# A change to a kernel

A Trainium2 kernel in raw Bass. Each change is traced through the code before it is run; then its result is given, and at the end why.

## The inputs

From the reference program:

~~~python
D_MODEL = 1024
BATCH = 1
SEQ = 256
DEPTH = 2
MEM_LEN = 256
ROPE_THETA = 500000.0
ROPE_FRAC = 4
LN_EPS = 1e-5
NEG_INF = -1e30
DEEPNORM_ALPHA = (2 * DEPTH) ** 0.25
DEEPNORM_BETA = (8 * DEPTH) ** -0.25
A_HEADS = 4
A_QK_DIM = D_MODEL // 32
A_V_DIM = 2 * A_QK_DIM
A_QBLK = 128
B_HEADS = 6
B_HEAD_DIM = D_MODEL // 16
B_GROUPS = ((128, 1), (512, 4), (2048, 16))
C_HEADS = 4
C_K_DIM = 3 * D_MODEL // 64
C_V_DIM = 3 * D_MODEL // 32
C_GATE_RANK = 16
C_GATE_TAU = 16.0
C_CHUNK = 16
IN_SPLITS = (
    A_HEADS * 2 * A_QK_DIM, A_HEADS * 2 * A_QK_DIM, A_HEADS * A_V_DIM,
    B_HEADS * B_HEAD_DIM, B_HEADS * B_HEAD_DIM, B_HEADS * B_HEAD_DIM,
    C_HEADS * C_K_DIM, C_HEADS * C_K_DIM, C_HEADS * C_V_DIM, C_HEADS * C_V_DIM,
    C_GATE_RANK,
)
IN_BOUNDS = tuple(int(c) for c in np.cumsum((0,) + IN_SPLITS))
IN_COLS = IN_BOUNDS[-1]
VALUE_SLOTS = (2, 5, 8)
XA_HEADS = 4
XA_HEAD_DIM = D_MODEL // XA_HEADS
N_EXPERTS = 8
TOP_K = 2
F_MOE = 7 * D_MODEL // 2
~~~

The reference program's inputs, by name, type and shape:

~~~text
x: float32 [1, 256, 1024]
mem: float32 [1, 256, 1024]
positions: int32 [1, 256]
w_in: float32 [2, 1024, 3088]
lam_q1: float32 [2, 32]
lam_k1: float32 [2, 32]
lam_q2: float32 [2, 32]
lam_k2: float32 [2, 32]
diff_norm_g: float32 [2, 64]
gla_wa2: float32 [2, 16, 192]
gla_ba: float32 [2, 192]
gla_norm_g: float32 [2, 96]
w_out: float32 [2, 1024, 1024]
ln_mix_g: float32 [2, 1024]
ln_mix_b: float32 [2, 1024]
xa_wq: float32 [2, 1024, 1024]
xa_wkv: float32 [2, 1024, 2048]
xa_wo: float32 [2, 1024, 1024]
ln_xa_g: float32 [2, 1024]
ln_xa_b: float32 [2, 1024]
ffd_w13: float32 [1, 1024, 5632]
ffd_w2: float32 [1, 2816, 1024]
moe_router: float32 [1, 1024, 8]
moe_w13: float32 [1, 8, 1024, 7168]
moe_w2: float32 [1, 8, 3584, 1024]
ln_ffn_g: float32 [2, 1024]
ln_ffn_b: float32 [2, 1024]
~~~

## The kernel

This version passes the check below. Parts that the changes do not touch are left out, as marked.

~~~python
import math
from contextlib import ExitStack
import numpy as np
import concourse.bass as bass
from concourse import mybir
F32 = mybir.dt.float32
I32 = mybir.dt.int32
F32R = mybir.dt.float32r
ALU = mybir.AluOpType
ACT = mybir.ActivationFunctionType
AX = mybir.AxisListType.X
P = 128
D = 1024
S = 256
T = S // P
KC = D // P
N = 512
DEPTH = 2
ALPHA = (2 * DEPTH) ** 0.25
EPS = 1e-5
NEG = -1e30
THETA = 500000.0
AH, AQ, AV = 4, 32, 64
BH, BD = 6, 64
CH, CK, CV, CR = 4, 48, 96, 16
# ... lines 26 to 29 left out
C_Q, C_K, C_VAL, C_G, C_RANK = 1920, 2112, 2304, 2688, 3072
IN_COLS = 3088
F_DENSE = 2816
# ... lines 33 to 38 stand in the diff
RAW_ORDER = (6, 4, 0, 1, 2, 5, 3)
HALF = KC * N // 2
IN_P, KV_P, OUT_P, Q_P, O_P = 6, 4, 2, 2, 2
MIX_PANELS = IN_P + KV_P + OUT_P + Q_P + O_P
# ... lines 43 to 46 left out
DENSE_HALVES = [(l, n, g) for l in range(DEPTH) for n in range(L1 if l == 0 else MIX_PANELS)
                for g in range(1 if n == L1 - 1 else 2)]
SPLIT_HALVES = DENSE_HALVES
HALF_AT = {name: i for i, name in enumerate(DENSE_HALVES)}
# ... lines 51 to 56 left out
def high_homes():
    homes = {}
    turn = 0
    for l, n, g in SPLIT_HALVES:
# ... lines 61 to 71 left out
        else:
            stage = (n - IN_P - KV_P) // 2
            at = 2 * ((n - IN_P - KV_P) % 2) + g
# ... lines 75 to 78 left out
HIGH_HOME = high_homes()
HIGH_BEFORE = {name: max((m for m in SPLIT_HALVES[:i] if HIGH_HOME[m] == HIGH_HOME[name]), default=None)
               for i, name in enumerate(SPLIT_HALVES)}
MOE_PAIRS = F_MOE // N
# ... lines 83 to 90 left out
LEVELS = 7
# ... lines 92 to 94 left out
def shape_constants():
    i = np.arange(P)
    q = np.arange(S).reshape(T, P).T
    k = np.arange(S)
    dist = q[:, :, None] - k[None, None, :]
    mask_a = np.where(dist >= 0, 0.0, NEG).astype(np.float32)
    times = ((dist >= 0) & (dist <= 128)).astype(np.int64)
    for dilation in (4, 16):
        times = times + ((dist >= 0) & (dist % dilation == 0))
    mask_b = np.where(times > 0, np.log(np.maximum(times, 1)), NEG).astype(np.float32)
    level = np.zeros((P, LEVELS, P // 2), np.int32)
    for v in range(LEVELS):
        half = (P // 2) >> v
        block = i // (2 * half)
        lower = (i // half) % 2 == 0
        level[:, v, :] = (block[:, None] == block[~lower][None, :]) & lower[:, None]
    square = np.stack([np.eye(P), i[:, None] < i[None, :], np.ones((P, P)),
                       np.broadcast_to(i[None, :] + 1, (P, P))], 1).astype(np.float32)
    freq = (THETA ** (-np.arange(0, 2 * ROPE, 2, dtype=np.float32) / np.float32(2 * ROPE))).astype(np.float32)
    e = np.arange(NE, dtype=np.float32)
    earlier = (e[None, :] < e[:, None]).astype(np.float32).ravel()
# ... lines 116 to 123 stand in the diff
        def sb(name, shape, dt=F32):
            return ctx.enter_context(nc.sbuf_tensor(name, shape, dt))
        def sem(name):
            return ctx.enter_context(nc.semaphore(name))
        with ExitStack() as scope:
            ring_r = scope.enter_context(nc.sbuf_tensor("ring_r", [P, RAW_SLOTS, HALF], F32R))
        ring = sb("ring", [P, RAW_SLOTS, HALF])
# ... lines 131 to 144 stand in the diff
        mv = sb("mv", [P, T, 2])
        var = sb("var", [P, 8])
# ... lines 147 to 186 left out
        with ExitStack() as scope:
# ... lines 188 to 191 left out
            memT_hi = twin("memT_r", [P, KC, S])[:, :, :]
# ... lines 193 to 195 left out
        late = sb("late", [P, 4 * KC * N])[:, :]
        xT = sb("xT", [P, KC, S])
        tr = late[:, 0:4096].rearrange("p (b s) -> p b s", b=16)
        kT = late[:, 4096:6144].rearrange("p (c s) -> p c s", c=KC)
        v_mem = late[:, 6144:8192].rearrange("p (t d) -> p t d", t=T)
        o_tok = late[:, 8192:10240].rearrange("p (t d) -> p t d", t=T)
        dec = late[:, 10240:14336].rearrange("p (v n) -> p v n", v=8)
        s4 = late[:, 14336:16384].rearrange("p (b i k) -> p b i k", b=2, i=4)
        hg = dec[:, 0:4, :].rearrange("p (b t) n -> p b t n", b=2)
        x_hi = xT_r[:, :, :]
        x_lo = late_r[:, 0:2048].rearrange("p (c s) -> p c s", c=KC)
# ... lines 207 to 213 stand in the diff
        h = sb("h", [P, T, IN_COLS])
        hflat = h[:, :, :].rearrange("p t n -> p (t n)")
        h_hi = h_r[:, :, :].rearrange("p t n -> p (t n)")[:, 0:F_DENSE // P * S].rearrange("p (c s) -> p c s", s=S)
        h_lo = late_r[:, 2048:2048 + F_DENSE // P * S].rearrange("p (c s) -> p c s", s=S)
# ... lines 218 to 224 left out
        high = {"spare": ring_r[:, RAW_SLOTS - 1, :], "ring": ring_r[:, DENSE_SLOTS, :], "o_tok": late_r[:, 8192:10240], "dec_late": late_r[:, 12288:14336],
                "qk": qk_r[:, :, :, :].rearrange("p m n s -> p (m n s)"), "tr": late_r[:, 2048:4096],
                "dec_early": late_r[:, 10240:12288], "keys": late_r[:, 4096:6144], "v_mem": late_r[:, 6144:8192],
                "probs": late_r[:, 14336:16384], "xT": xT_r[:, :, :].rearrange("p c s -> p (c s)")}
        high_split = {"h_qk": h_r[:, :, A_Q:B_VAL].rearrange("p t (s n) -> p s t n", s=2)[:, :, :, 0:N],
# ... lines 230 to 244 stand in the diff
        angr = sb("angr", [P, 2, T, ROPE])
        trig = sb("trig", [P, 2, T, ROPE])
        rt = s4[:, 0, :, 0:T * 24 * 4].rearrange("p n (t k) -> p n t k", t=T)
        wr_split = sb("wr_split", [P, 2, KC, CR], F32R)
# ... lines 249 to 251 left out
        zz = dec[:, 0:3, 0:T * CH * CK]
        oa_sq = decay_sum[:, :, :, :].rearrange("p b t s -> p (b t s)").rearrange("p (t n) -> p t n", t=T)
        lamp = sb("lamp", [P, 2, AQ])
        lams = sb("lams", [P, 4])
        nmax = sb("nmax", [P, 2, 4])
# ... lines 257 to 264 stand in the diff
        ln_in = sem("ln_in")
        dense_in = [sem(f"dense_in{s}") for s in range(DENSE_SLOTS)]
        dense_used = sem("dense_used")
        dense_hi, dense_lo = sem("dense_hi"), sem("dense_lo")
# ... lines 269 to 272 left out
        tp_taken = [sem(f"tp_taken{b}") for b in range(4)]
# ... lines 274 to 322 left out
        y_half, y_high, y_split = sem("y_half"), sem("y_high"), sem("y_split")
        scattered = [sem(f"scattered{b}") for b in range(2)]
# ... lines 325 to 343 stand in the diff
            def cols(w, c0, width=N):
                return w.rearrange("(c p) n -> p c n", p=P)[:, :, c0:c0 + width]
            for w, count in ((a["w_in"][l], IN_P), (a["xa_wkv"][l], KV_P), (a["w_out"][l], OUT_P),
# ... lines 347 to 356 left out
        def dense_src(l, n, g):
            src = w_panel(l, n)
            c = 2 if n >= L1 - W2_P else 4
            return src[:, c * g:c * (g + 1), :]
# ... lines 361 to 363 left out
        def raw_half(l, n, g):
            return dense_view(ring[:, HALF_AT[l, n, g] % DENSE_SLOTS, :], l, n, g)
# ... lines 366 to 391 left out
        def wait_used(engine, index):
# ... lines 393 to 398 left out
            elif IN_P <= n < IN_P + KV_P:
                engine.wait_ge(kv_psum, 2 * KV_P * l + 2 * (n - IN_P) + 2)
# ... lines 401 to 405 left out
        def cross_bank(t, i):
            return ps[:, 4 + 2 * t + i // 2, i % 2 * S:(i % 2 + 1) * S]
        sent = nc.dram_tensor("sent_rows", (NE + EXTRA + 1, P, D), F32).ap()
        xg, y_out = x[:, 0, :], x[:, 1, :]
# ... lines 410 to 442 stand in the diff
                    sp.dma_start(sent[n], a["zeros"]).then_inc(rows_in if n else rows_stored, 16)
            def load_rows(i):
                sp.dma_start(xg, sent[i]).then_inc(rows_in, 16)
            def load_ln(k):
                l, s = divmod(k, 3)
                g, b = (("ln_mix_g", "ln_mix_b"), ("ln_xa_g", "ln_xa_b"), ("ln_ffn_g", "ln_ffn_b"))[s]
                if k:
                    sp.wait_ge(ln_done, T * k)
                for n, w in enumerate((g, b)):
                    sp.dma_start(ln_gb[:, n, :], a[w][l:l + 1, :].to_broadcast([P, D])).then_inc(ln_in, 16)
            def dense(l, n):
                for g in range(1 if n == L1 - 1 else 2):
                    at = HALF_AT[l, n, g]
                    if at == 0:
                        continue
                    if at >= DENSE_SLOTS:
                        wait_used(sp, at - DENSE_SLOTS)
# ... lines 460 to 483 stand in the diff
                if q < 4 * MOE_PAIRS:
# ... lines 485 to 491 left out
                sp.dma_start(slot, src).then_inc(raw_in[q % RAW_SLOTS], 16)
            def item_halves(i, e, first=0):
                for q in range(first, ITEM_HALVES):
                    if first and q == first + 6:
                        load_ln(5)
                    sp.wait_ge(lo_ready, ITEM_HALVES * i + (q - RAW_SLOTS + 1))
                    item_half(q, i, e)
                    if first and q == 34:
                        sp.wait_ge(rows_moved, 16 * 2 * T)
                        sp.wait_ge(acc_init, 1)
# ... lines 502 to 504 left out
                    if not first and q == 14:
                        sp.wait_ge(y_high, 2 * i)
                        sp.dma_start(sent[i], y_out).then_inc(rows_stored, 16)
            for q, slot in enumerate(RAW_ORDER):
                if slot < DENSE_SLOTS:
                    wait_used(sp, max(i for i in range(len(DENSE_HALVES)) if i % DENSE_SLOTS == slot))
                elif slot == DENSE_SLOTS:
                    wait_used(sp, max(HALF_AT[name] for name in SPLIT_HALVES if HIGH_HOME[name] == "ring"))
                else:
                    sp.wait_ge(gla_out, T * DEPTH)
# ... lines 515 to 518 left out
            sp.wait_ge(table_ready, 1)
# ... lines 520 to 524 left out
            for m, (t, at) in enumerate(((0, slice(0, D)), (1, slice(0, N)), (1, slice(N, D)))):
                sp.wait_ge(ln_done, T * 5 + m + 1)
                sp.dma_start(out[0].rearrange("(t p) d -> p t d", p=P)[:, t, at], acc[:, t, at]).then_inc(out_done, 16)
            sp.wait_ge(out_done, 16 * 3)
        @block.gpsimd
        def _(pool):
# ... lines 531 to 539 left out
            def send_rows():
                pool.wait_ge(rows_in, CLEARED)
                pool.wait_ge(rows_stored, 16)
                pool.wait_ge(ln_done, T * (3 * DEPTH - 1))
# ... lines 544 to 572 left out
        def _(act):
# ... lines 574 to 578 left out
            def take(l, n, t, dst, signal):
# ... lines 580 to 582 left out
                act.copy(dst, ps[:, b, :]).then_inc(signal, 1)
                act.wait_ge(signal, signal_count[signal.name] + 1)
# ... lines 585 to 587 left out
            def turn(m, dst, tiles=range(T)):
                for t in tiles:
                    b = 2 * t
                    act.wait_ge(tp_ready[b], m + 1)
# ... lines 592 to 602 stand in the diff
                    k = dense_splits[0]
                    name = SPLIT_HALVES[k]
                    at = HALF_AT[name]
# ... lines 606 to 611 stand in the diff
                act.wait_ge(kv_psum, 2 * KV_P * l + i + 1)
                act.copy(piece_out(i), ps[:, piece_bank(i), :]).then_inc(kv_act, 1)
            for n, (dst, src) in enumerate((
                (pos_i[:, :], a["positions"][0].rearrange("(t p) -> p t", p=P)),
                (rows[:, :], a["rows"]),
            )):
                act.dma_start(dst, src, allow_slow_non_contiguous=(n == 0)).then_inc(pos_in, 16)
            def first_high():
                act.wait_ge(first_in, 16)
                act.copy(high_half(*SPLIT_HALVES[0])[:, 0:2, :], raw_half(*SPLIT_HALVES[0])[:, 0:2, :]).then_inc(first_hi, 1)
            def rest_high():
# ... lines 623 to 638 stand in the diff
            for l in range(DEPTH):
                for n in range(IN_P):
                    take(l, n, 0, h[:, 0, n * N:(n + 1) * N], h_act)
                    if l == 1 and n == 0:
                        turn_split(TURN["x3", l - 1], (1,))
# ... lines 644 to 650 stand in the diff
                            act.wait_ge(rope_done, l + 1)
                        split_high(2)
# ... lines 653 to 659 stand in the diff
                        act.copy(rankT, ps[0:CR, 4, 0:S]).then_inc(rankT_sb, 1)
# ... lines 661 to 667 left out
                    if n == 4:
                        split_high(1)
                        act.wait_ge(decT_psum, l + 1)
                        act.copy(tr[:, 14:16, :], ps[:, 6, :].rearrange("p (b s) -> p b s", b=2)).then_inc(decT_sb, 1)
                        act.wait_ge(h_dve, IN_P * l + 5)
# ... lines 673 to 676 left out
                        act.mul(cpad[:, :, 0:CH, 0:CK], h[:, :, C_Q:C_K].rearrange("p t (h k) -> p t h k", h=CH),
                                CK ** -0.5).then_inc(cqk_ready, 1)
                        act.copy(cpad[:, :, CH:2 * CH, 0:CK],
                                 h[:, :, C_K:C_VAL].rearrange("p t (h k) -> p t h k", h=CH)).then_inc(cqk_ready, 1)
# ... lines 681 to 697 left out
                for u in range(UNITS):
                    if u == 4:
                        act.wait_ge(pv_done, UNITS * l + 4)
                        act.copy(o_tok[:, :, 0:S], ps[:, 0, :].rearrange("p (t n) -> p t n", t=T)).then_inc(oa_taken, 1)
# ... lines 702 to 879 left out
        def _(dve):
# ... lines 881 to 886 left out
            def take(l, n, t, dst, signal):
# ... lines 888 to 890 left out
                dve.tensor_copy(dst, ps[:, b, :]).then_inc(signal, 1)
                signal_count[signal.name] += 1
                dve.wait_ge(signal, signal_count[signal.name])
                dve.sem_inc(acc_taken[b], 1)
            def turn(m, dst, tiles=range(T)):
                for t in tiles:
                    b = 2 * t + 1
                    dve.wait_ge(tp_ready[b], m + 1)
                    dve.tensor_copy(dst[:, 4:8, t * P:(t + 1) * P],
                                    ps[:, 4 + b, :].rearrange("p (c s) -> p c s", c=4)).then_inc(tp_taken[b], 1)
# ... lines 901 to 903 left out
            def layer_norm(k, xx, t, of_squares=None, parts=1):
# ... lines 905 to 915 left out
                for m in range(parts):
                    at = slice(m * D // parts, (m + 1) * D // parts)
                    done(dve.scalar_tensor_tensor(xx[:, at], xx[:, at], rstd[:, t:t + 1], ln_gb[:, 1, at], ALU.mult, ALU.add))
                    dve.sem_inc(ln_done, 1)
            def residual(l, n0, n, t):
# ... lines 921 to 924 left out
                done(dve.scalar_tensor_tensor(xs, xs, ALPHA, ps[:, b, :], ALU.mult, ALU.add))
# ... lines 926 to 940 stand in the diff
                    name = SPLIT_HALVES[k]
                    dve.wait_ge(dense_hi, k + 1)
                    dve.tensor_tensor(as_high(low_half(*name), *name), as_high(raw_half(*name), *name),
                                      high_half(*name).bitcast(F32), ALU.subtract).then_inc(dense_lo, 1)
                    dense_splits[0] += 1
            def low(q, i):
                dve.wait_ge(hi_ready, ITEM_HALVES * i + (q + 1))
                dve.tensor_tensor(w_lo[:, q % SPLIT_SLOTS, :], ring[:, RAW_ORDER[q % RAW_SLOTS], :],
                                  w_hi[:, q % SPLIT_SLOTS, :].bitcast(F32), ALU.subtract).then_inc(lo_ready, 1)
# ... lines 950 to 962 stand in the diff
            done(dve.tensor_tensor(ang[:, 0, :, :], pos[:, :].unsqueeze(2).to_broadcast([P, T, ROPE]),
                                   freq.unsqueeze(1).to_broadcast([P, T, ROPE]), ALU.mult))
            done(dve.tensor_scalar(ang[:, 1, :, :], ang[:, 0, :, :], 1.0 / (2 * math.pi), MAGIC, ALU.mult, ALU.add))
            done(dve.tensor_scalar(ang[:, 1, :, :], ang[:, 1, :, :], MAGIC, None, ALU.subtract))
# ... lines 967 to 988 left out
            def level_exponents(v):
                half = (P // 2) >> v
                sums_v = decay_sum[:, :, :, :].rearrange("p a t s -> p (a t s)").rearrange("p (n w) -> p n w", w=2 * half)
                into = dec[:, v, :].rearrange("p (n w) -> p n w", w=2 * half)
# ... lines 993 to 1000 left out
            for l in range(DEPTH):
                lam_init = 0.8 - 0.6 * math.exp(-0.3 * l)
                for n in range(IN_P):
                    if l == 1 and n == 0:
                        layer_norm(2, x, 1)
                        split_low(1)
# ... lines 1007 to 1013 stand in the diff
                        dve.wait_ge(wr_high, l + 1)
                        dve.tensor_tensor(wr_lo, w_rank[:, l, :, :], wr_hi.bitcast(F32), ALU.subtract).then_inc(wr_ready, 1)
                    if n < IN_P - 2:
# ... lines 1017 to 1019 left out
                    if l == 0 and n == 1:
                        dve.wait_ge(const_in, 16 * CONSTS)
# ... lines 1022 to 1027 left out
                    if n == 2:
                        dve.wait_ge(h_act, IN_P * l + 3)
# ... lines 1030 to 1157 left out
                def combine(s):
# ... lines 1159 to 1163 left out
                    else:
# ... lines 1165 to 1167 left out
                        for hp in range(2):
                            into = st[:, hp].rearrange("p b (n w) -> p b n w", n=n)[:, :, :, half:]
# ... lines 1170 to 1193 left out
                for t in range(T):
# ... lines 1195 to 1198 left out
                    oc = o_tok[:, t, S + BH * BD:D]
                    done(dve.tensor_tensor(oc, oc, h[:, t, C_G:C_RANK], ALU.mult))
                    dve.sem_inc(mixed, 1)
                turn_split(TURN["mix", l], (0,))
                split_low(1)
# ... lines 1204 to 1209 stand in the diff
                layer_norm(3 * l, x, 0)
                residual(l, out_p, 0, 1)
                turn_split(TURN["x1", l], (0,))
# ... lines 1213 to 1265 left out
                else:
# ... lines 1267 to 1276 left out
                    def scale(t, g):
                        at = slice(g * N, (g + 1) * N)
# ... lines 1279 to 1297 left out
                    def first_select(t, signal):
# ... lines 1299 to 1301 left out
                        dve.tensor_scalar(sel[:, t, :], place, slot[:, t, 0:1], None, ALU.is_equal).then_inc(signal, 1)
# ... lines 1303 to 1321 left out
                if l == 0:
                    for n in range(FFN_CHUNKS + 1):
# ... lines 1324 to 1341 left out
                        if n >= 1:
                            m = n - 1
                            c = min(4, F_DENSE // P - 4 * m)
                            for t in range(T):
                                at = (slice(None), slice(4 * m, 4 * m + c), slice(t * P, (t + 1) * P))
                                dve.wait_ge(h_split, 2 * m + t + 1)
                                dve.tensor_tensor(h_lo[at],
                                                  ps[:, 4 + 2 * (m % 2) + t, 0:c * P].rearrange("p (c s) -> p c s", c=c),
                                                  h_hi[at].bitcast(F32), ALU.subtract).then_inc(hT_sb[t], 1)
# ... lines 1351 to 1357 stand in the diff
                        done(ins)
                    dve.sem_inc(router_scaled, 1)
# ... lines 1360 to 1370 left out
                    dve.wait_ge(gb_psum, 1)
# ... lines 1372 to 1377 left out
            def misc_low(j, i, hi, lo, split, count):
                b = j % 2
                dve.wait_ge(split, count)
                dve.tensor_tensor(lo, ps[:, 6 + b, :].rearrange("p (c s) -> p c s", c=4), hi.bitcast(F32),
                                  ALU.subtract).then_inc(misc_taken[b], 1)
# ... lines 1383 to 1516 left out
        def _(pe):
            def turn_tile(m, src, t):
                for g in range(2):
                    b = 2 * t + g
                    if m:
                        pe.wait_ge(tp_taken[b], m)
                    for c in range(4):
                        k = 4 * g + c
                        ins = pe.transpose(ps[:, 4 + b, c * P:(c + 1) * P], src[:, t, k * P:(k + 1) * P], ident)
                    ins.then_inc(tp_ready[b], 1)
            def turned(m, t):
                for b in (2 * t, 2 * t + 1):
                    pe.wait_ge(tp_taken[b], m + 1)
# ... lines 1530 to 1537 left out
            STEPS = 24
            def gemm(l, n, tiles=range(T), steps=range(STEPS)):
                u = acc_use(l, n)
                _, _, w = w_panel(l, n).shape
                for t in tiles:
                    b = 2 * (u % 2) + t
                    if u >= 2 and steps[0] == 0:
                        pe.wait_ge(acc_taken[b], u // 2)
                    for step in steps:
                        g, m, c = step // 12, step // 4 % 3, step % 4
                        if t == 0 and c == 0:
                            part_ready(l, n, g, m)
                        p, q = HI_LO[m]
                        k = 4 * g + c
                        if p == 1 and MIX_PANELS - O_P <= n < MIX_PANELS:
                            lhs = xa_lo[t][:, k, :]
                        else:
                            lhs = (x_hi, x_lo)[p][:, k, t * P:(t + 1) * P]
                        weights = low_half(l, n, g)[:, c, :] if q else high_chunk(l, n, g, c)
                        ins = pe.matmul(ps[:, b, 0:w], lhs, weights, start=(step == 0), stop=(step == STEPS - 1))
                        if t == T - 1 and step == 11:
                            ins.then_inc(dense_used, 1)
                    if steps[-1] == STEPS - 1:
                        ins.then_inc(acc_ready[b], 1)
# ... lines 1562 to 1564 left out
            def piece(l, i, chunks=range(KC)):
# ... lines 1566 to 1575 left out
                for step in chunks:
                    if n < 2:
                        block, c0 = divmod(step, 4)
                        parts = (2 * c0, 2 * c0 + 1)
                    else:
                        parts = (step,)
                    for k in parts:
                        g, c = divmod(k, 4)
                        if c == 0 and t == 0 and (n >= 2 or block == 0):
                            pe.wait_ge(dense_lo, SPLIT_AT[l, IN_P + n, g] + 1)
# ... lines 1586 to 1600 left out
            def keep_warm(count):
                warm = above[:, 0, :, :, :].rearrange("p t e f -> p (t e f)")
                for _ in range(count):
# ... lines 1604 to 1627 stand in the diff
                    gemm(l, 0, (0,))
                    gemm(l, 1, (0,), range(16))
                    pe.wait_ge(ln_done, T * 3 * l)
                    turn_tile(TURN["x3", l - 1], x, 1)
# ... lines 1632 to 1644 stand in the diff
                        ins = pe.matmul(ps[0:CR, 4, 0:S], (wr_hi, wr_lo)[q][:, k, :], (x_hi, x_lo)[p][:, k, :],
                                        start=(m == 0 and k == 0), stop=(m == 2 and k == KC - 1))
                ins.then_inc(rankT_psum, 1)
# ... lines 1648 to 1655 stand in the diff
                                    start=True, stop=True)
# ... lines 1657 to 1775 left out
                for s in range(GSTEPS):
# ... lines 1777 to 1782 left out
                    if s == 0:
                        for pair in range(2):
                            for t in range(T):
                                b = 2 * pair + t
                                at = slice(t * P, (t + 1) * P)
# ... lines 1788 to 1791 left out
                    elif s <= LEVELS:
                        for b in range(4):
                            at, up = slice(b * P, (b + 1) * P), slice(b * (P // 2), (b + 1) * (P // 2))
# ... lines 1795 to 1967 left out
                else:
# ... lines 1969 to 1977 left out
                    def router(t, g):
# ... lines 1979 to 1984 left out
                    def rank(t):
                        pe.wait_ge(chosen_ready, t + 1)
                        at = ps[:, 5 - t, 0:NE]
# ... lines 1988 to 2074 left out
            def item(i, first=False, final=False):
                for q in range(4 * MOE_PAIRS):
# ... lines 2077 to 2084 left out
                    chunks = [(k, k == 0, k == KC - 1) for k in range(4 * r, 4 * r + 4)]
                    products(i, q, 2 * (n % 2) + g, xe_hi, xe_lo, chunks, slice(0, N)).then_inc(half_used, 1)
                    if q % 4 == 3 and n >= 1:
                        turn_item(n - 1, i, n - 1)
                def second(q, g):
                    chunks = [(k, k == 0, k == 4 * MOE_PAIRS - 1)
# ... lines 2091 to 2130 left out
                for t in range(T):
                    scatter(last, 2 * t + n)
# ... lines 2133 to 2144 stand in the diff
        args[name] = nc.dram_tensor(f"in_{name}_dram", value.shape, mybir.dt.from_np(value.dtype),
                                    kind="ExternalInput").ap()
    result = nc.dram_tensor("out_0_dram", (1, S, D), F32, kind="ExternalOutput").ap()
# ... lines 2148 to 2150 left out
~~~

## The check

Each version is built for the chip and then run in the instruction-level simulator with its race detector on. The run must end, and the outputs must be finite and agree with the reference within bounds. A version can fail by a data race, a semaphore race, a deadlock, NaN or inf, wrong values, a read of memory that it has not written, or a refusal by the build. The simulator fills memory that was never written with NaN and refuses most reads of bytes that still belong to an earlier tile. The race detector takes semaphore waits and drains, with what follows from them, as order. Queue order serves between TensorE's matmuls and transposes, except in the row-tile case below; on another engine it does not order a compute instruction's write after an earlier compute instruction's read, whatever the distance. It also counts as data races, when nothing orders them, two engines on one PSUM bank and 32-partition quadrant, reads included; two matmuls from different row tiles of one tiling mode into one bank and quadrant; and two Pool instructions in which different Q7 cores both read or both write the same 16 partitions, the cores being counted from each operand's start partition. A wait on an engine's compute instruction covers its earlier compute instructions. Most reads of SBUF or PSUM bytes last written under another tensor's name are refused, padding included.

## Change 1, to the kernel above

~~~diff
--- before.py
+++ after.py
@@ -33,6 +33,7 @@
 NE, F_MOE = 8, 3584
 EXTRA = 3
 ROPE = 8
+X_PARTS = (slice(0, 2), slice(2, 4), slice(4, 8))
 RAW_SLOTS = 7
 DENSE_SLOTS = 5
 SPLIT_SLOTS = 3
@@ -116,8 +117,23 @@
     rows = np.concatenate([freq, e, earlier])
     rows = np.broadcast_to(rows[None, :], (P, rows.size)).astype(np.float32)
     zeros = np.zeros((P, D), np.float32)
-    return {"zeros": zeros, "mask_a": mask_a, "mask_b": mask_b, "level": level, "square": square,
-            "rows": np.ascontiguousarray(rows)}
+    return {"zeros": zeros, "level": level, "rows": np.ascontiguousarray(rows)}, (square, mask_a, mask_b)
+def side_by_side(parts):
+    return np.ascontiguousarray(np.concatenate([np.asarray(v, np.float32).reshape(P, -1) for v in parts], 1))
+def laid_out(given, shaped):
+    def columns(v):
+        return v.reshape(S, KC, P).transpose(2, 1, 0)
+    def on_all(*vs):
+        return [np.broadcast_to(v.reshape(1, -1), (P, v.size)) for v in vs]
+    square, mask_a, mask_b = shaped
+    lam = np.stack([given[name] for name in ("lam_q1", "lam_k1", "lam_q2", "lam_k2")], 1)
+    router = given["moe_router"][0].reshape(KC, P, NE).transpose(1, 0, 2)
+    rank = given["w_in"][:, :, C_RANK:].reshape(DEPTH, KC, P, CR).transpose(2, 0, 1, 3)
+    ln = np.stack([given[name][DEPTH - 1].reshape(KC, P).T for name in ("ln_xa_g", "ln_xa_b")], 1)
+    return {"xT": np.ascontiguousarray(columns(given["x"][0])), "memT": np.ascontiguousarray(columns(given["mem"][0])),
+            "kept_consts": side_by_side([square, router, ln]),
+            "dense_consts": side_by_side([mask_a, mask_b] + on_all(lam, given["diff_norm_g"], given["gla_norm_g"],
+                                                                   given["gla_ba"]) + [rank])}
 def bass_decoder(nc, a, out):
     ctx = ExitStack()
     with ctx:
@@ -131,14 +147,15 @@
         ringf = ring[:, :, :].rearrange("p s n -> p (s n)")
         x = sb("x", [P, T, D])
         ln_gb = sb("ln_gb", [P, 2, D])
-        square = sb("square", [P, 4, P])
+        kept_consts = sb("kept_consts", [P, 4 * P + KC * NE + 2 * KC])
+        square = kept_consts[:, 0:4 * P].rearrange("p (n s) -> p n s", n=4)
         ident, before, ones, place = (square[:, n, :] for n in range(4))
         rows = sb("rows", [P, ROPE + NE + NE * NE])
         freq = rows[:, 0:ROPE]
         eid = rows[:, ROPE:ROPE + NE]
         earlier = rows[:, ROPE + NE:].rearrange("p (e f) -> p e f", e=NE)
-        w_router = sb("w_router", [P, KC, NE])
-        ln_cols = sb("ln_cols", [P, 2, KC])
+        w_router = kept_consts[:, 4 * P:4 * P + KC * NE].rearrange("p (c e) -> p c e", c=KC)
+        ln_cols = kept_consts[:, 4 * P + KC * NE:].rearrange("p (m c) -> p m c", m=2)
         router_gb = sb("router_gb", [P, KC, 2 * NE])
         logit_gb = sb("logit_gb", [P, 2 * NE])
         stats = sb("stats", [P, T, 2, 6])
@@ -207,7 +224,8 @@
         xa_lo = [late_r[:, c0:c0 + D].rearrange("p (c s) -> p c s", c=KC) for c0 in (11264, 4096)]
         gla_sq = late[:, 14336:15360].rearrange("p (t n) -> p t n", t=T)[:, :, 0:CH * CV]
         pT_cross = dec[:, 0:2, :].rearrange("p v (c s) -> p (v c) s", c=4)
-        mem_tok = late[:, 6144:8192].rearrange("p (t d) -> p t d", t=T)
+        mem_raw = late[:, 6144:8192].rearrange("p (c s) -> p c s", c=KC)
+        x_raw = late[:, 0:2048].rearrange("p (c s) -> p c s", c=KC)
         sg = s4[:, 0, :, :].rearrange("p i k -> p (i k)").rearrange("p (t n) -> p t n", t=T)
         memT = sb("memT", [P, KC, S])
         centred = memT[:, 0:D // S, :].rearrange("p c s -> p (c s)")
@@ -230,15 +248,16 @@
                       "h_gate": h_r[:, :, 2 * D:3 * D].rearrange("p t (s n) -> p s t n", s=2)}
         pT = qk[:, 0, :, :].rearrange("p n s -> p (n s)").rearrange("p (c s) -> p c s", c=8)
         memT_lo = sb("memT_lo", [P, KC, S], F32R)[:, :, :]
-        mask_a = sb("mask_a", [P, T, S])
-        mask_b = sb("mask_b", [P, T, S])
+        sizes = (T * S, T * S, DEPTH * 4 * AQ, DEPTH * AV, DEPTH * CV, DEPTH * CH * CK, DEPTH * KC * CR)
+        ends = np.cumsum(sizes).tolist()
+        dense_consts = sb("dense_consts", [P, ends[-1]])
+        mask_a, mask_b, lamv, g_a, g_c, ba, w_rank = (dense_consts[:, e - n:e] for n, e in zip(sizes, ends))
+        mask_a, mask_b = (v.rearrange("p (t s) -> p t s", t=T) for v in (mask_a, mask_b))
+        lamv = lamv.rearrange("p (l m k) -> p l m k", l=DEPTH, m=4)
+        g_a, g_c, ba = (v.rearrange("p (l k) -> p l k", l=DEPTH) for v in (g_a, g_c, ba))
+        w_rank = w_rank.rearrange("p (l c r) -> p l c r", l=DEPTH, c=KC)
         level = sb("level", [P, LEVELS, P // 2], I32)
-        lamv = sb("lamv", [P, DEPTH, 4, AQ])
-        g_a = sb("g_a", [P, DEPTH, AV])
-        g_c = sb("g_c", [P, DEPTH, CV])
-        ba = sb("ba", [P, DEPTH, CH * CK])
         wa2 = sb("wa2", [CR, DEPTH, CH * CK])
-        w_rank = sb("w_rank", [P, DEPTH, KC, CR])
         pos_i = sb("pos_i", [P, T], I32)
         pos = sb("pos", [P, T])
         ang = sb("ang", [P, 2, T, ROPE])
@@ -257,8 +276,8 @@
         sums = sb("sums", [P, 4 * UNITS])
         rsum = sb("rsum", [P, 4 * UNITS])
         ps = ctx.enter_context(nc.psum_tensor("ps", [P, 8, N], F32))
-        x_in, mem_in = sem("x_in"), sem("mem_in")
-        x_rest, rank_in = sem("x_rest"), sem("rank_in")
+        xT_in, acts_in = [sem("xT_in0"), sem("xT_in1")], sem("acts_in")
+        xT_hi, xT_lo = sem("xT_hi"), sem("xT_lo")
         first_in, first_hi = sem("first_in"), sem("first_hi")
         warm_set = sem("warm_set")
         pos_in, const_in = sem("pos_in"), sem("const_in")
@@ -325,19 +344,19 @@
         added = [sem(f"added{b}") for b in range(2)]
         acc_init = sem("acc_init")
         out_done = sem("out_done")
-        cols_in, router_scaled, gb_psum = sem("cols_in"), sem("router_scaled"), sem("gb_psum")
+        router_scaled, gb_psum = sem("router_scaled"), sem("gb_psum")
         sel_first = sem("sel_first")
         last_added, mean_ready = sem("last_added"), sem("mean_ready")
         vstep = sem("vstep")
         sstep = sem("sstep")
         pstep = sem("pstep")
-        CONSTS = 13
+        CONSTS = 4
         POWERS = 3 + 3 * T
         KV_ACT = 8
-        TURN = {"x0": 0, "mem": 1}
+        TURN = {}
         for l in range(DEPTH):
             for n, name in enumerate(("mix", "x1", "q", "xa", "x2", "x3")):
-                TURN[name, l] = 2 + 6 * l + n
+                TURN[name, l] = 6 * l + n
         def acc_use(l, n):
             return l * L1_ACC + (n if n < IN_P else n - KV_P)
         def w_panel(l, n):
@@ -410,33 +429,19 @@
         block = ctx.enter_context(nc.Block())
         @block.sync
         def _(sp):
-            def load_x(t, signal):
-                sp.dma_start(x[:, t, :], a["x"][0].rearrange("(t p) d -> p t d", p=P)[:, t, :]).then_inc(signal, 16)
-            load_x(0, x_in)
-            sp.dma_start(ident, a["square"][:, 0, :]).then_inc(x_in, 16)
-            sp.dma_start(raw_half(*SPLIT_HALVES[0])[:, 0:2, :], dense_src(*SPLIT_HALVES[0])[:, 0:2, :])\
-                .then_inc(first_in, 16)
-            sp.dma_start(raw_half(*SPLIT_HALVES[0])[:, 2:4, :], dense_src(*SPLIT_HALVES[0])[:, 2:4, :])\
-                .then_inc(dense_in[0], 16)
-            load_x(1, x_rest)
+            for part, chunks in enumerate(X_PARTS):
+                sp.dma_start(x_raw[:, chunks, :], a["xT"][:, chunks, :]).then_inc(xT_in[part] if part < 2 else acts_in, 16)
+                if part < 2:
+                    sp.dma_start(raw_half(*SPLIT_HALVES[0])[:, chunks, :], dense_src(*SPLIT_HALVES[0])[:, chunks, :])\
+                        .then_inc((first_in, dense_in[0])[part], 16)
             def load_constants():
                 for dst, src in (
-                    (square[:, 1:4, :], a["square"][:, 1:4, :]),
-                    (mask_a[:, :, :], a["mask_a"]), (mask_b[:, :, :], a["mask_b"]), (level[:, :, :], a["level"]),
-                    (lamv[:, :, 0, :], a["lam_q1"].unsqueeze(0).to_broadcast([P, DEPTH, AQ])),
-                    (lamv[:, :, 1, :], a["lam_k1"].unsqueeze(0).to_broadcast([P, DEPTH, AQ])),
-                    (lamv[:, :, 2, :], a["lam_q2"].unsqueeze(0).to_broadcast([P, DEPTH, AQ])),
-                    (lamv[:, :, 3, :], a["lam_k2"].unsqueeze(0).to_broadcast([P, DEPTH, AQ])),
-                    (g_a[:, :, :], a["diff_norm_g"].unsqueeze(0).to_broadcast([P, DEPTH, AV])),
-                    (g_c[:, :, :], a["gla_norm_g"].unsqueeze(0).to_broadcast([P, DEPTH, CV])),
-                    (ba[:, :, :], a["gla_ba"].unsqueeze(0).to_broadcast([P, DEPTH, CH * CK])),
+                    (dense_consts[:, :], a["dense_consts"]),
+                    (kept_consts[:, :], a["kept_consts"]),
+                    (level[:, :, :], a["level"]),
                     (wa2[:, :, :], a["gla_wa2"].rearrange("l r n -> r l n")),
-                    (w_router[:, :, :], a["moe_router"][0].rearrange("(c p) e -> p c e", p=P)),
                 ):
                     sp.dma_start(dst, src).then_inc(const_in, 16)
-            def load_rank(l):
-                sp.dma_start(w_rank[:, l, :, :], a["w_in"][l].rearrange("(c p) n -> p c n", p=P)[:, :, C_RANK:])\
-                    .then_inc(rank_in, 16)
             def clear_rows(part):
                 each = (NE + EXTRA + 1) // KV_P
                 for n in range(each * part, each * (part + 1)):
@@ -460,24 +465,21 @@
                     sp.dma_start(raw_half(l, n, g), dense_src(l, n, g)).then_inc(dense_in[at % DENSE_SLOTS], 16)
                     if (l, n, g) == (0, 2, 0):
                         load_constants()
-                        load_rank(0)
             for l in range(DEPTH):
                 for n in range(L1 if l == 0 else MIX_PANELS):
                     dense(l, n)
                     if l == 0 and n == 1:
-                        sp.dma_start(mem_tok, a["mem"][0].rearrange("(t p) d -> p t d", p=P)).then_inc(mem_in, 16)
-                    if l == 0 and n == 4:
-                        load_rank(1)
+                        sp.wait_ge(xT_lo, 3)
+                        sp.dma_start(mem_raw, a["memT"]).then_inc(acts_in, 16)
+                    if l == 0 and n == IN_P:
+                        sp.wait_ge(xT_lo, 4)
+                        sp.dma_start(x[:, :, :], a["x"][0].rearrange("(t p) d -> p t d", p=P)).then_inc(acts_in, 16)
                     if l == DEPTH - 1 and IN_P <= n < IN_P + KV_P:
                         clear_rows(n - IN_P)
                     if n == IN_P + KV_P + OUT_P - 1:
                         load_ln(3 * l)
                     if n == MIX_PANELS - 1:
                         load_ln(3 * l + 1)
-                    if l == 0 and n == MIX_PANELS - 1:
-                        for m, w in enumerate(("ln_xa_g", "ln_xa_b")):
-                            sp.dma_start(ln_cols[:, m, :], a[w][DEPTH - 1].rearrange("(c p) -> p c", p=P),
-                                         allow_slow_non_contiguous=True).then_inc(cols_in, 16)
                     if n == L1 - 1:
                         load_ln(3 * l + 2)
             def item_half(q, i, e):
@@ -592,11 +594,11 @@
                     act.copy(dst[:, 0:4, t * P:(t + 1) * P],
                              ps[:, 4 + b, :].rearrange("p (c s) -> p c s", c=4)).then_inc(tp_taken[b], 1)
             dense_splits = [0]
-            def turn_split(m, tiles=range(T), groups=range(2), high_into=x_hi):
+            def turn_split(m, tiles=range(T)):
                 for t in tiles:
-                    for g in groups:
+                    for g in range(2):
                         act.wait_ge(tp_ready[2 * t + g], m + 1)
-                        act.copy(high_into[:, 4 * g:4 * g + 4, t * P:(t + 1) * P],
+                        act.copy(x_hi[:, 4 * g:4 * g + 4, t * P:(t + 1) * P],
                                  ps[:, 4 + 2 * t + g, :].rearrange("p (c s) -> p c s", c=4)).then_inc(x_split, 1)
             def split_high(count):
                 for _ in range(count):
@@ -606,6 +608,8 @@
                     act.wait_ge(dense_in[at % DENSE_SLOTS], 16 * (at // DENSE_SLOTS + 1))
                     if HIGH_BEFORE[name]:
                         wait_used(act, HALF_AT[HIGH_BEFORE[name]])
+                    elif HIGH_HOME[name] == "v_mem":
+                        act.wait_ge(xT_lo, 4)
                     act.copy(high_half(*name), as_high(raw_half(*name), *name)).then_inc(dense_hi, 1)
                     dense_splits[0] += 1
             def take_piece(l, i):
@@ -623,16 +627,19 @@
                 act.wait_ge(dense_in[0], 16)
                 act.copy(high_half(*SPLIT_HALVES[0])[:, 2:4, :], raw_half(*SPLIT_HALVES[0])[:, 2:4, :]).then_inc(dense_hi, 1)
                 dense_splits[0] += 1
-            turn_split(TURN["x0"], (0,), (0,))
+            def first_x(part):
+                act.wait_ge(xT_in[part] if part < 2 else acts_in, 16)
+                act.copy(x_hi[:, X_PARTS[part], :], x_raw[:, X_PARTS[part], :]).then_inc(xT_hi, 1)
+            first_x(0)
             first_high()
-            turn_split(TURN["x0"], (0,), (1,))
+            first_x(1)
             rest_high()
+            first_x(2)
             def high(q, i, first=False):
                 act.wait_ge(raw_in[q % RAW_SLOTS], 96 * i + 16 * (q // RAW_SLOTS + 1))
                 if not first:
                     act.wait_ge(half_used, ITEM_HALVES * i + (q + 1))
                 act.copy(w_hi[:, q % SPLIT_SLOTS, :], ring[:, RAW_ORDER[q % RAW_SLOTS], :]).then_inc(hi_ready, 1)
-            turn_split(TURN["x0"], (1,))
             split_high(3)
             act.wait_ge(angles, 1)
             act.activation(trig[:, :, :, :], angr[:, :, :, :], ACT.Sin).then_inc(trig_ready, 1)
@@ -644,7 +651,8 @@
                     if n == 1:
                         split_high(2)
                         if l == 0:
-                            turn_split(TURN["mem"], high_into=memT_hi)
+                            act.wait_ge(acts_in, 32)
+                            act.copy(memT_hi, mem_raw).then_inc(xT_hi, 1)
                         split_high(2)
                     if 2 <= n < IN_P - 2:
                         if n == IN_P - 3:
@@ -653,7 +661,8 @@
                     if n == 5:
                         split_high(1)
                     if n == 1:
-                        act.wait_ge(rank_in, 16 * (l + 1))
+                        if l == 0:
+                            act.wait_ge(const_in, 16 * CONSTS)
                         act.copy(wr_hi, w_rank[:, l, :, :]).then_inc(wr_high, 1)
                     if n == 2:
                         act.wait_ge(rankT_psum, l + 1)
@@ -926,15 +935,15 @@
                 dve.sem_inc(acc_taken[b], 1)
                 done(dve.bn_stats(stats[:, t, n, :], xs))
             x_turns, dense_splits = [0], [0]
-            def turn_split(m, tiles=range(T), low_into=None, high=x_hi, low=x_lo):
+            def turn_split(m, tiles=range(T), low_into=None):
                 for t in tiles:
                     for g in range(2):
                         x_turns[0] += 1
                         at = (slice(None), slice(4 * g, 4 * g + 4), slice(t * P, (t + 1) * P))
                         dve.wait_ge(x_split, x_turns[0])
-                        into = low[at] if low_into is None else low_into[t][:, 4 * g:4 * g + 4, :]
+                        into = x_lo[at] if low_into is None else low_into[t][:, 4 * g:4 * g + 4, :]
                         dve.tensor_tensor(into, ps[:, 4 + 2 * t + g, :].rearrange("p (c s) -> p c s", c=4),
-                                          high[at].bitcast(F32), ALU.subtract).then_inc(tp_taken[2 * t + g], 1)
+                                          x_hi[at].bitcast(F32), ALU.subtract).then_inc(tp_taken[2 * t + g], 1)
             def split_low(count):
                 for _ in range(count):
                     k = dense_splits[0]
@@ -950,13 +959,19 @@
             def first_low(chunks):
                 return dve.tensor_tensor(low_half(*SPLIT_HALVES[0])[:, chunks, :], raw_half(*SPLIT_HALVES[0])[:, chunks, :],
                                          high_half(*SPLIT_HALVES[0])[:, chunks, :].bitcast(F32), ALU.subtract)
-            turn_split(TURN["x0"], (0,))
+            def first_x(part):
+                chunks = X_PARTS[part]
+                dve.wait_ge(xT_hi, part + 1)
+                dve.tensor_tensor(x_lo[:, chunks, :], x_raw[:, chunks, :], x_hi[:, chunks, :].bitcast(F32), ALU.subtract)\
+                    .then_inc(xT_lo, 1)
+            first_x(0)
             dve.wait_ge(first_hi, 1)
             first_low(slice(0, 2))
+            first_x(1)
             dve.wait_ge(dense_hi, 1)
             first_low(slice(2, 4)).then_inc(dense_lo, 1)
             dense_splits[0] += 1
-            turn_split(TURN["x0"], (1,))
+            first_x(2)
             split_low(3)
             dve.wait_ge(pos_in, 32)
             done(dve.tensor_copy(pos[:, :], pos_i[:, :]))
@@ -1007,7 +1022,8 @@
                         turn_split(TURN["x3", l - 1], (1,))
                     take(l, n, 1, h[:, 1, n * N:(n + 1) * N], h_dve)
                     if l == 0 and n == 1:
-                        turn_split(TURN["mem"], high=memT_hi, low=memT_lo)
+                        dve.wait_ge(xT_hi, 4)
+                        dve.tensor_tensor(memT_lo, mem_raw, memT_hi.bitcast(F32), ALU.subtract).then_inc(xT_lo, 1)
                     if n < IN_P - 2:
                         split_low(1)
                     if n == 1:
@@ -1204,6 +1220,8 @@
                 turn_split(TURN["mix", l], (1,))
                 split_low(2)
                 out_p = IN_P + KV_P
+                if l == 0:
+                    dve.wait_ge(acts_in, 48)
                 residual(l, out_p, 0, 0)
                 split_low(1)
                 residual(l, out_p, 1, 0)
@@ -1351,7 +1369,6 @@
                         if n < FFN_CHUNKS:
                             split_low(2)
                     split_low(2 * W2_P - 1 - 4)
-                    dve.wait_ge(cols_in, 32)
                     for m in range(2):
                         ins = dve.tensor_tensor(router_gb[:, :, m * NE:(m + 1) * NE], w_router[:, :, :],
                                                 ln_cols[:, m, :].unsqueeze(2).to_broadcast([P, KC, NE]), ALU.mult)
@@ -1604,24 +1621,22 @@
                     pe.matmul(ps[:, 0, 0:P], warm, warm, start=True, stop=True)
             pe.wait_ge(warm_set, 1)
             keep_warm(7)
-            pe.wait_ge(x_in, 32)
-            turn_tile(TURN["x0"], x, 0)
-            keep_warm(3)
             for l in range(DEPTH):
                 if l == 0:
-                    pe.wait_ge(tp_taken[0], TURN["x0"] + 1)
-                    gemm(l, 0, (0,), (0, 1, 4, 5))
-                    pe.wait_ge(dense_hi, 1)
-                    gemm(l, 0, (0,), (2, 3, 6, 7))
-                    pe.wait_ge(x_rest, 16)
-                    turn_tile(TURN["x0"], x, 1)
-                    gemm(l, 0, (0,), range(8, 12))
-                    pe.wait_ge(tp_taken[2], TURN["x0"] + 1)
-                    gemm(l, 0, (1,), range(12))
-                    pe.wait_ge(tp_taken[1], TURN["x0"] + 1)
-                    gemm(l, 0, (0,), range(12, STEPS))
-                    pe.wait_ge(tp_taken[3], TURN["x0"] + 1)
-                    gemm(l, 0, (1,), range(12, STEPS))
+                    for part in range(2):
+                        pe.wait_ge(xT_hi, part + 1)
+                        for m in range(2):
+                            if m == 1:
+                                pe.wait_ge(xT_lo, part + 1)
+                            if part == 1:
+                                pe.wait_ge(dense_hi, 1)
+                            for t in range(T):
+                                gemm(l, 0, (t,), range(4 * m + 2 * part, 4 * m + 2 * part + 2))
+                    for t in range(T):
+                        gemm(l, 0, (t,), range(8, 12))
+                    pe.wait_ge(xT_lo, 3)
+                    for t in range(T):
+                        gemm(l, 0, (t,), range(12, STEPS))
                     gemm(l, 1)
                 else:
                     turned(TURN["x3", l - 1], 0)
@@ -1632,13 +1647,7 @@
                     gemm(l, 1, (0,), range(16, STEPS))
                     turned(TURN["x3", l - 1], 1)
                     gemm_pair(l, 0, 1)
-                if l == 0:
-                    pe.wait_ge(mem_in, 16)
-                    for t in range(T):
-                        turn_tile(TURN["mem"], mem_tok, t)
                 gemm(l, 2)
-                if l == 0:
-                    pe.wait_ge(tp_taken[0], TURN["mem"] + 1)
                 pe.wait_ge(wr_ready, l + 1)
                 for m, (p, q) in enumerate(HI_LO):
                     for k in range(KC):
@@ -1648,8 +1657,7 @@
                 gemm(l, 3)
                 pe.wait_ge(rankT_sb, l + 1)
                 if l == 0:
-                    for t in range(T):
-                        turned(TURN["mem"], t)
+                    pe.wait_ge(xT_lo, 4)
                     pe.wait_ge(const_in, 16 * CONSTS)
                 for t in range(T):
                     ins = pe.matmul(ps[:, 5, t * CH * CK:(t + 1) * CH * CK], rankT[:, t * P:(t + 1) * P], wa2[:, l, :],
@@ -2133,12 +2141,17 @@
 _INS = ["x", "mem", "positions", "w_in", "lam_q1", "lam_k1", "lam_q2", "lam_k2", "diff_norm_g", "gla_wa2", "gla_ba",
         "gla_norm_g", "w_out", "ln_mix_g", "ln_mix_b", "xa_wq", "xa_wkv", "xa_wo", "ln_xa_g", "ln_xa_b",
         "ffd_w13", "ffd_w2", "moe_router", "moe_w13", "moe_w2", "ln_ffn_g", "ln_ffn_b"]
+_PACKED = ("mem", "lam_q1", "lam_k1", "lam_q2", "lam_k2", "diff_norm_g", "gla_ba", "gla_norm_g", "moe_router")
 def kernel(**inputs):
     import concourse.bacc as bacc
     from concourse.bass_utils import run_bass_kernel_spmd as run
     nc = bacc.Bacc("TRN2", target_bir_lowering=False, num_devices=1, dynamic_dma_scratch_size=4096)
     given = {name: np.ascontiguousarray(inputs[name]) for name in _INS}
-    given.update(shape_constants())
+    constants, shaped = shape_constants()
+    given.update(constants)
+    given.update(laid_out(given, shaped))
+    for name in _PACKED:
+        del given[name]
     arrays, args = {}, {}
     for name, value in given.items():
         arrays[f"in_{name}_dram"] = value
~~~

### Trace

1. The hunks in order.
- `X_PARTS` = chunks 0:2, 2:4, 4:8.
- Host side: `shape_constants` returns a pair; `side_by_side` and `laid_out` are new.
- `kept_consts` holds square, router and ln columns.
- `mem_tok` becomes `mem_raw`, and `x_raw` is new, both in `late`.
- `dense_consts` packs masks, lamv, g_a, g_c, ba and w_rank.
- Semaphores `xT_in[2]`, `acts_in`, `xT_hi`, `xT_lo` replace `x_in`, `x_rest`, `mem_in`, `rank_in`. `cols_in` goes, `CONSTS` = 4, and TURN starts at 0.
- SP: new first loads, four constant DMAs, mem load, late x load.
- ACT: `first_x`, mem copy, `v_mem` wait, const wait.
- DVE: `first_x`, mem low half, wait for x, `cols_in` wait removed.
- PE: x0 and mem transposes removed, first gemm reordered.
- `_PACKED` inputs are deleted.

2. Host layouts. `columns` turns [256,1024] into (S,KC,P), then (P,KC,S), so [p,c,s] = v[s, 128c+p], the transposed layout. Router is (KC,P,NE) to (P,KC,NE). Rank is 3088−3072 = 16 columns, (DEPTH,KC,P,CR) to (P,DEPTH,KC,CR). ln stacks [P,KC] at axis 1, giving (P,2,KC). lam stacks at axis 1, giving (DEPTH,4,AQ), which matches "(l m k)". All agree with the views.

3. Widths. `sizes` = 512, 512, 256, 128, 192, 384, 256; the sum is 2240, equal to the seven separate tensors. `kept_consts` = 512+64+16 = 592, equal to the three it replaces. Growth is nil apart from rounding. The slice order mask_a, mask_b, lamv, g_a, g_c, ba, w_rank matches the host list with rank last.

4. Do `x_raw` and `x_lo` clash? `x_raw` is `late[:, 0:2048]` and `x_lo` is `late_r[:, 0:2048]`, apparently the same bytes. `first_x` on DVE reads `x_raw[:, chunks]` and writes `x_lo[:, chunks]`: exact overlap, element on element. `tensor_tensor` has no two-port mode by the Trainium skill's VectorE page, so no half-split hazard arises. ACT reads the same chunk before it, and the DVE waits `xT_hi` part+1. Each chunk's bytes were last written under `late` when read as `late`, and later reads through `x_lo` find them written as `late_r`. Parts are disjoint, so the DMA of part 2 touches neither finished part.

5. Semaphore values of `acts_in`. x part 2 gives 16. The mem DMA is issued after `sp.wait_ge(xT_lo, 3)`, and the third `xT_lo` follows `xT_hi` 3, which follows ACT's `acts_in` ≥ 16. The x DMA is issued after `xT_lo` ≥ 4, which follows `acts_in` ≥ 32 on ACT. So no two are in flight together, and 16, 32 and 48 each have one meaning. `const_in` has four concurrent DMAs, but every printed wait asks for all 64.

6. Startup order. ACT: x part 0, first_high, x part 1, rest_high, x part 2. DVE: x part 0 (`xT_hi` 1), `first_hi`, first_low, x part 1 (`xT_hi` 2), `dense_hi` 1, first_low, x part 2 (`xT_hi` 3). Neither stream waits backward. SP blocks at `xT_lo` 3 only after halves 1 to 3 are issued; half 0 came first. No cycle.

7. First gemm. Part 0: wait `xT_hi` 1, steps 0,1 for t=0 and 1; wait `xT_lo` 1, steps 4,5. Part 1: `xT_hi` 2, `dense_hi` 1, steps 2,3; `xT_lo` 2, steps 6,7. Then steps 8 to 11, then `xT_lo` 3 and steps 12 to 23. Does m=1 use the low x? HI_LO is unprinted; the old order ran steps 4 to 7 with only a high-weight wait added, which fits (1,0). Whichever way, x high and low of chunks 0 to 3 are both ordered before steps 8 to 11. `part_ready` is called for t=0 at steps 0, 4, 8, 12, 16 and 20, the same set as before.

8. Accumulation. Step 0 starts bank 0 for t=0 and bank 1 for t=1; the interleaved groups sit in different banks, so neither start clears the other. `dense_used` fires once, at t=1 step 11; `acc_ready` fires for each tile at step 23. The g=1 `dense_used` is likewise not added by any condition (`step == 11` only), as before.

9. Mem path. ACT at n=1 waits `acts_in` 32 and copies to `memT_hi`, making `xT_hi` 4. DVE after its take of panel 1 waits 4, writes `memT_lo` and makes `xT_lo` 4. PE waits `xT_lo` 4 where `turned(mem)` stood, before the constants' matmul, so later key/value pieces are covered.

10. Can the new `v_mem` wait deadlock? `elif HIGH_HOME[name] == "v_mem"` waits `xT_lo` 4. If that half were 4 or 5, ACT would block before its own mem copy. Lines 61 to 71 are unprinted, but the old code had no wait there: `mem_tok` lay in the same bytes, protected only because ACT's `turn_split(TURN["mem"])` came first, so the home belongs to half 6 or later. From half 6 on, ACT's mem copy is already behind it, and DVE needs `split_low(1)` of halves 4 and 5 and panel 1. Halves 2 and 3 feed panel 1 and were split earlier. It advances. The same wait orders the overwrite after DVE's last read of `mem_raw`.

11. Constants. Issued by SP after half 4, which needs no slot wait. ACT's `const_in` 64 wait before `w_rank` is reachable; DVE's `wr_lo` follows `wr_high`. At l=1 the earlier wait holds. `ident` moved to `kept_consts`: its first printed readers are the turns after the mixer, past PE's `const_in` wait. `ln_cols` is covered by DVE's `const_in` wait at n=1, so dropping `cols_in` loses nothing.

12. x. The DMA follows panel 6, and its bytes have no earlier printed writer. DVE's first read is `residual`, after `acts_in` 48; it waits before both tiles. PE turns of x follow `ln_done`.

13. Renumbered turns. "mix",0 is m=0: no `tp_taken` wait, and consumers wait `tp_ready` 1. `x_turns` also starts at 0 and ACT's `x_split` no longer counts x0 or mem, so both agree. Does skipping the wait expose banks 4 to 7? The old wait covered only mem evacuations, which are gone. Bank 4 for the rank product has no earlier user now, and bank 5 none either. The waits for other users in the left-out lines are not altered.

14. Removed inputs: all printed uses of the nine `_PACKED` names are gone. `w_in`, `x` and `ln_xa_*` remain, and `given` is packed before deletion.

15. No fault found. The riskiest new access is the high half over `mem_raw`, closed by `act.wait_ge(xT_lo, 4)`; next comes the in-place x split, closed by `dve.wait_ge(xT_hi, part + 1)`. The remaining doubt is the unseen homes and TURN users. The forecast is a pass.

Verdict before the run: it passes the check (chance of passing: 88 in 100).

### Result

The version passed the check. It also gave the right result on a Trainium2 chip.

## Why change 1 passed

A near version failed with a data race:

~~~text
RaceCondition: Single-core race (core 0)
WRITE(late_r) without proper synchronization with prior op READ(late) which is DVE instruction #23, but this WRITE is only synchronized with DVE instructions through #21.
Prior Instruction I-2867 : DVE TensorTensor wait:S[xT_hi]>=4 out=[dt.float32r@memT_lo_set:[[2048, 128], [1, 2048]]] in=[dt.float32@late_set+6144:[[16384, 128], [1, 2048]], dt.float32@memT_r_set:[[2048, 128], [1, 2048]]] op=AluOpType.subtract  update:S[xT_lo]++1
Current Instruction I-1260 : ACT TensorCopy wait:S[dense_in3]>=32 out=[dt.float32r@late_r_set+6144:[[16384, 128], [1, 2048]]] in=[dt.float32@ring_set+6144:[[14336, 128], [1, 2048]]]  update:S[dense_hi]++1
~~~

From that version to this one:

~~~diff
--- before.py
+++ after.py
@@ -609,4 +609,6 @@
                     if HIGH_BEFORE[name]:
                         wait_used(act, HALF_AT[HIGH_BEFORE[name]])
+                    elif HIGH_HOME[name] == "v_mem":
+                        act.wait_ge(xT_lo, 4)
                     act.copy(high_half(*name), as_high(raw_half(*name), *name)).then_inc(dense_hi, 1)
                     dense_splits[0] += 1
~~~

The riskiest place is `mem_raw`, `late[:, 6144:8192]`, because the high-half home `"v_mem"` is `late_r[:, 6144:8192]`, the same bytes. The change makes DVE read them: `dve.tensor_tensor(memT_lo, mem_raw, memT_hi.bitcast(F32), ALU.subtract).then_inc(xT_lo, 1)`. ACT's own copy `act.copy(memT_hi, mem_raw)` comes earlier in its stream, but ACT never learned that DVE had finished.

The near version lacked `elif HIGH_HOME[name] == "v_mem":` with `act.wait_ge(xT_lo, 4)`. Its message names the pair: DVE's read I-2867 at `late_set+6144`, and ACT's write I-1260 at `late_r_set+6144`, which waits only for `dense_in3` >= 32. With five slots that is half 8. It has no predecessor in that home, so the `HIGH_BEFORE` branch gives no wait. The fourth `xT_lo` increment is exactly the mem subtraction, so the added wait orders the write after the read.

In the kernel before the change, PE read `mem_tok` and ACT waited for `tp_ready` in `turn_split(TURN["mem"], ...)`; DVE read only PSUM and `memT_hi`. The wait closes no cycle: ACT's mem copy lies ahead of half 8.

The deciding rule, that order between two engines needs a semaphore, is stated by the skill's architecture page and applied by the message.

The trace in hindsight. The forecast was right. Step 10 decided it: it found the overlap of `mem_raw` with `"v_mem"` and named the wait that orders ACT's write after DVE's read. Step 10 could place the home only at "half 6 or later", from the passing code's lack of a wait; the message's `dense_in3` >= 32 gives half 8, which fits. Step 7 guessed the order of `HI_LO`, whose line is not printed, but closed steps 8 to 11 either way. Step 13 leaned on left-out users of the turn banks. The pass and the right result on the chip settle the doubts about homes, turn numbers and the new wait.

To carry over. When a change replaces a staged PSUM read by a direct SBUF read on another engine, find every later writer of those bytes, under any name, and check that it waits for that engine's read and not only for its own engine's.
